# A change to a kernel

A Trainium2 kernel in raw Bass. Each change is traced through the code before it is run; then its result is given, and at the end why.

## The inputs

From the reference program:

~~~python
D_MODEL = 1024
BATCH = 1
SEQ = 1024
DEPTH = 1
DEC_BATCH = 1
DEC_SEQ = 32
PAST_LEN = 2048
CHUNK = 64
HEAD_DIM = 64
N_SB_HEADS = 8
N_SWA_HEADS = 8
N_SWA_KV_HEADS = 2
SWA_GROUP = N_SWA_HEADS // N_SWA_KV_HEADS
WINDOW = 128
N_BAND = WINDOW // CHUNK + 1
SB_BLOCK = 128
SB_WIDTH = N_SB_HEADS * HEAD_DIM
SWA_WIDTH = N_SWA_HEADS * HEAD_DIM
SWA_KV_WIDTH = N_SWA_KV_HEADS * HEAD_DIM
MIX_WIDTH = SB_WIDTH + SWA_WIDTH
IN_WIDTH = 3 * SB_WIDTH + SWA_WIDTH + 2 * SWA_KV_WIDTH
SPLITS = (SB_WIDTH, 2 * SB_WIDTH, 3 * SB_WIDTH, 3 * SB_WIDTH + SWA_WIDTH,
          3 * SB_WIDTH + SWA_WIDTH + SWA_KV_WIDTH)
N_KEYS = 128
N_EXPERTS = N_KEYS * N_KEYS
N_PEER_HEADS = 8
PEER_QUERY_DIM = 256
PEER_HALF = PEER_QUERY_DIM // 2
PEER_TOPK = 16
PEER_BLOCK = 128
RMS_EPS = 1e-6
kernel_name = 'stickbreak_swa_peer_streaming_step'
_drawn_inputs = setup_inputs
def setup_inputs(seed: int = 0) -> dict:
    key = jax.random.key(seed)
    ks = jax.random.split(key, 20)
    def nrm(k, shape, scale):
        return jax.random.normal(k, shape, jnp.float32) * scale
    return {
        'x_prompt': nrm(ks[0], (BATCH, SEQ, D_MODEL), 1.0),
        'x_sample': nrm(ks[1], (DEC_BATCH, DEC_SEQ, D_MODEL), 1.0),
        'cache_sb_k': nrm(ks[2], (DEPTH, DEC_BATCH, PAST_LEN, N_SB_HEADS, HEAD_DIM), 1.0),
        'cache_sb_v': nrm(ks[3], (DEPTH, DEC_BATCH, PAST_LEN, N_SB_HEADS, HEAD_DIM), 1.0),
        'cache_swa_k': nrm(ks[4], (DEPTH, DEC_BATCH, WINDOW, N_SWA_KV_HEADS, HEAD_DIM), 1.0),
        'cache_swa_v': nrm(ks[5], (DEPTH, DEC_BATCH, WINDOW, N_SWA_KV_HEADS, HEAD_DIM), 1.0),
        'norm_mix': 1.0 + nrm(ks[6], (DEPTH, D_MODEL), 0.1),
        'w_in': nrm(ks[7], (DEPTH, D_MODEL, IN_WIDTH), D_MODEL ** -0.5),
        'swa_sinks': nrm(ks[8], (DEPTH, N_SWA_HEADS), 1.0),
        'norm_sb_out': 1.0 + nrm(ks[9], (DEPTH, SB_WIDTH), 0.1),
        'norm_swa_out': 1.0 + nrm(ks[10], (DEPTH, SWA_WIDTH), 0.1),
        'w_out': nrm(ks[11], (DEPTH, MIX_WIDTH, D_MODEL), MIX_WIDTH ** -0.5),
        'norm_ffn': 1.0 + nrm(ks[12], (DEPTH, D_MODEL), 0.1),
        'w_peer_q': nrm(ks[13], (DEPTH, D_MODEL, N_PEER_HEADS * PEER_QUERY_DIM), D_MODEL ** -0.5),
        'peer_keys_1': nrm(ks[14], (DEPTH, N_KEYS, PEER_HALF), PEER_HALF ** -0.5),
        'peer_keys_2': nrm(ks[15], (DEPTH, N_KEYS, PEER_HALF), PEER_HALF ** -0.5),
        'peer_u': nrm(ks[16], (DEPTH, N_EXPERTS, D_MODEL), D_MODEL ** -0.5),
        'peer_v': nrm(ks[17], (DEPTH, N_EXPERTS, D_MODEL), 0.5),
        'norm_final': 1.0 + nrm(ks[18], (D_MODEL,), 0.1),
    }
def setup_inputs(seed=0):
    import zlib
    import numpy as np
    out = dict(_drawn_inputs(seed))
    spreads = {}
    factors = {}
    for name, (base, spread) in spreads.items():
        noise = np.random.default_rng([zlib.crc32(name.encode()), seed]).standard_normal(out[name].shape)
        drawn = base * np.exp(spread * noise) if base else spread * noise
        out[name] = __import__('jax').numpy.asarray(drawn.astype(out[name].dtype))
    for name, factor in factors.items():
        out[name] = (out[name] * factor).astype(out[name].dtype)
    return out
~~~

## The kernel

This version passes the check below. Parts that the changes do not touch are left out, as marked.

~~~python
from contextlib import ExitStack
import numpy as np
import concourse.bass as bass
from concourse import mybir
ALU = mybir.AluOpType
ACT = mybir.ActivationFunctionType
AXX = mybir.AxisListType.X
F32 = mybir.dt.float32
U32 = mybir.dt.uint32
P = 128
DM = 1024
DK = DM // P
SEQ = 1024
NT = SEQ // P
TS = 32
TOK = SEQ + TS
# ... lines 17 to 26 left out
PH = 8
TOPK = 16
# ... lines 29 to 31 left out
SCALE = HD ** -0.5
MASKED = -1e30
LOWEST = -3.0e38
PAIR_ROWS = [(a, TOPK // (a + 1)) for a in range(TOPK)]
# ... lines 36 to 41 stand in the diff
    before = (s[:, None] < s[None, :]).astype(np.float32)
    c = {
        "ident": np.eye(P, dtype=np.float32),
        "neg_suffix": -suffix,
        "neg_ones": -np.ones((P, P), np.float32),
        "visible": before,
        "hidden": np.tile((1 - before) * np.float32(MASKED), (1, 4)).astype(np.float32),
        "rank_iota": np.tile(np.arange(NCAND, dtype=np.float32), (P, 1)),
    }
    slopes = (2.0 ** (-8.0 * np.arange(1, NH + 1, dtype=np.float32) / NH)).astype(np.float32)
    q, k = np.arange(P), np.arange(2 * P) - P
    dist = np.abs(q[:, None] - k[None, :]).astype(np.float32)
    lo = (q // CHUNK) * CHUNK - WIN
    seen = (k[None, :] >= lo[:, None]) & (k[None, :] < lo[:, None] + WIN + CHUNK)
    bias = np.where(seen[:, None, :], -slopes[None, :, None] * dist[:, None, :], MASKED)
    first = np.where((k >= 0)[None, None, :], bias, MASKED)
# ... lines 58 to 63 stand in the diff
    nc.scalar.activation(work, mean, ACT.Ln)
    act.drain()
    return nc.scalar.activation(out, work, ACT.Exp, scale=-0.5)
def rsqrt_newton(nc, dve, mean, guess, work, out):
    nc.vector.tensor_tensor(work, guess, guess, ALU.mult)
    dve.drain()
    nc.vector.tensor_tensor(work, work, mean, ALU.mult)
    dve.drain()
    nc.vector.tensor_scalar(work, work, -0.5, 1.5, ALU.mult, ALU.add)
    dve.drain()
    return nc.vector.tensor_tensor(out, work, guess, ALU.mult)
def hold(engine, sem, value):
    engine.wait_ge(sem, value)
    engine.nop(nofuse=True)
# ... lines 78 to 81 left out
def projection_phase(nc, io):
    with ExitStack() as ctx:
        sb = lambda name, shape: ctx.enter_context(nc.sbuf_tensor(name, shape, F32))
        ps = lambda name, shape: ctx.enter_context(nc.psum_tensor(name, shape, F32))
        sem = lambda name: ctx.enter_context(nc.semaphore(name))
        ident = sb("p1_ident", [P, P])
        g_mix = sb("g_mix", [P, DK])
        x_in = sb("x_in", [P, 2, DM])
        squares = sb("squares", [P, 2, DM])
        stat = sb("p1_stat", [P, 2, 6])
        xnT = sb("xnT", [P, DK, TOK])
# ... lines 93 to 132 left out
        def _(sp):
            sp.dma_start(ident[:], io["ident"]).then_inc(s_const, 16)
            sp.dma_start(g_mix[:], io["norm_mix"].rearrange("o (k p) -> p (o k)", p=P),
                         allow_slow_non_contiguous=True).then_inc(s_const, 16)
            def load_x(t, s, pair, rows):
                sp.wait_ge(s_xnT, t + 1)
                src = io["x_prompt"][bass.ds(t * P, P), :] if rows == P else io["x_sample"]
                sp.dma_start(x_in[0:rows, s, :], src).then_inc(s_x[s], 16)
            tiles(sp, load_x)
            def load_w(c, s):
                src = io["w_in"].rearrange("(k p) n -> p k n", p=P)[:, :, bass.ds(c * P, P)]
                sp.dma_start(w[:, s, :, :], src).then_inc(s_w[s], 16)
            load_w(0, 0)
            load_w(1, 1)
            with sp.Fori(0, C_END // 2 - 1) as pair:
                for s in range(2):
                    sp.wait_ge(s_mm, pair * 2 + (s + 1))
                    load_w(pair * 2 + (s + 2), s)
        @block.scalar
        def _(act):
            act.preload_act_table_set("natural_log_exp_and_others")
            def square(t, s, pair, rows):
                act.wait_ge(s_x[s], (pair + 1) * 16)
# ... lines 156 to 161 left out
            act.sem_inc(s_evA, 2)
            def evacuate(c, s, pair, kv, lo):
                act.wait_ge(s_mm, c + 1)
                act.wait_ge(s_st[s], pair * 16)
                act.wait_ge(s_tr, {C_QSB: 2, C_QSW: 10, C_KVSW: 10}[lo] if kv is None or lo == C_KVSW else kv + 1)
                scale = SCALE if kv is None else 1.0
                nc.scalar.activation(stage[:, s, 0:512], acc[s][:, 0:512], ACT.Copy, scale=scale)
                nc.scalar.activation(stage[:, s, SEQ:TOK], acc[s][:, 1024:1024 + TS], ACT.Copy,
                                     scale=scale).then_inc(s_evA, 1)
            columns(act, [evacuate])
        @block.vector
        def _(dve):
            dve.sem_inc(s_xnT, 2)
            dve.wait_ge(s_const, 32)
            def normalise(t, s, pair, rows):
                dve.wait_ge(s_sq, t + 1)
                nc.vector.tensor_scalar(stat[0:rows, s, 1:2], stat[0:rows, s, 0:1], 1.0 / DM, EPS,
                                        ALU.mult, ALU.add).then_inc(s_mean, 1)
# ... lines 180 to 187 left out
                src = acc[s][:, 0:DM].rearrange("p (k t) -> p k t", k=DK)[:, :, 0:rows]
# ... lines 189 to 192 left out
            def evacuate(c, s, pair, kv, lo):
# ... lines 194 to 196 left out
                nc.vector.tensor_scalar(stage[:, s, 512:1024], acc[s][:, 512:1024],
                                        SCALE if kv is None else 1.0, None, ALU.mult).then_inc(s_evD, 1)
            def natural(c, s, pair, kv, lo):
# ... lines 200 to 202 left out
                dve.wait_ge(s_ns[s], (pair - lo // 2) * 32 if lo == C_KV else (C_QSW - C_KV) // 2 * 32)
                nc.vector.tensor_copy(nat[:, s, 0:NT, :], turn[:].rearrange("p (t n) -> p t n", t=NT))
                nc.vector.tensor_copy(nat[0:TS, s, NT, :], acc[s][0:TS, 1152:1280]).then_inc(s_nat, 1)
            columns(dve, [evacuate, natural])
        @block.tensor
        def _(pe):
# ... lines 209 to 217 left out
            pe.sem_inc(s_tr, 2)
            pe.wait_ge(s_xnT, 2 + NT + 1)
            def project(c, s, pair, kv, lo):
                pe.wait_ge(s_w[s], (pair + 1) * 16)
# ... lines 222 to 233 left out
            def turn_natural(c, s, pair, kv, lo):
# ... lines 235 to 241 left out
                nc.tensor.transpose(acc[s][0:TS, 1152:1280], stage[:, s, SEQ:TOK], ident[:]).then_inc(s_tr, 1)
            columns(pe, [project, turn_natural])
        @block.gpsimd
        def _(pool):
# ... lines 246 to 249 left out
            def store_natural(c, s, pair, kv, lo):
# ... lines 251 to 254 left out
                pool.dma_start(io["nat"][0:SEQ, col].rearrange("(t p) n -> p t n", p=P),
                               nat[:, s, 0:NT, :]).then_inc(s_ns[s], 16)
                pool.dma_start(io["nat"][SEQ:TOK, col], nat[0:TS, s, NT, :]).then_inc(s_ns[s], 16)
# ... lines 258 to 261 left out
def attention_phase(nc, io):
    with ExitStack() as ctx:
        sb = lambda name, shape: ctx.enter_context(nc.sbuf_tensor("at_" + name, shape, F32))
        ps = lambda name, shape: ctx.enter_context(nc.psum_tensor("at_" + name, shape, F32))
        sem = lambda name: ctx.enter_context(nc.semaphore(name))
        ident = sb("ident", [P, P])
# ... lines 268 to 296 left out
        xnT = sb("xnT_sb", [P, DK, P])
# ... lines 298 to 309 left out
        z = ps("z", [P, 4 * 512])
        o_sb = ps("o_sb", [P, 512])
        wide = ps("wide", [P, 1024])
        o_sw = ps("o_sw", [P, 512])
# ... lines 314 to 320 stand in the diff
            step(0, True)
            with engine.Fori(1, NT) as t:
                step(t, False)
        def key_blocks(engine, t, first, n, diagonal, earlier):
            def one(step, j):
                step(engine.snap(n), t, j)
                engine.reg_add(n, n, 1)
            one(diagonal, t)
            if not first:
                with engine.Fori(0, t) as back:
# ... lines 331 to 336 left out
        def _(sync):
# ... lines 338 to 344 left out
            for dst, src in loads:
                sync.dma_start(dst, src).then_inc(S["const"], 16)
            for k0, g in ((0, "norm_sb_out"), (4, "norm_swa_out")):
                sync.dma_start(g_out[:, k0:k0 + 4], io[g].rearrange("o (k p) -> p (o k)", p=P),
                               allow_slow_non_contiguous=True).then_inc(S["const"], 16)
            sync.wait_ge(S["zeroed"], 4)
            n = counter(sync)
            def load_k(n, t, j):
                hold(sync, S["z"], n + 1)
                j = tile_index(nc, j)
                src = io["projT"][4:8, :, bass.ds(j * P, P)].rearrange("c p t -> p c t")
                sync.dma_start(kT[:], src).then_inc(S["k"], 16)
            def tile(t, first):
                hold(sync, S["z"], sync.snap(n) + 1)
                for half in range(2):
                    rows = slice(half * HD, (half + 1) * HD)
                    src = io["projT"][0:4, rows, bass.ds(t * P, P)].rearrange("c p t -> p c t")
                    sync.dma_start(q_pad[rows, :, half, :], src).then_inc(S["q"], 16)
                hold(sync, S["q"], (t + 1) * 32)
                key_blocks(sync, t, first, n, load_k, load_k)
            tiles(sync, tile)
            load_k(sync.snap(n), 0, 0)
            def group(g):
                base = (3 - g) * 512
                hold(sync, S["ckT"], g * 2)
                sync.dma_start(cache_k[:], io["cache_sb_k"][bass.ds(base, 512), :].rearrange(
                    "(b s) c -> s b c", s=P)).then_inc(S["ck"], 16)
                hold(sync, S["cpv"], g + 1)
                sync.dma_start(cache_v[:], io["cache_sb_v"][bass.ds(base, 512), :].rearrange(
                    "(b s) c -> s b c", s=P)).then_inc(S["cv"], 16)
# ... lines 375 to 388 left out
            ):
                sync.dma_start(dst, src).then_inc(S["copies"], 16)
            sync.wait_ge(S["copies"], 160)
        @block.gpsimd
        def _(pool):
# ... lines 394 to 397 left out
            def load_v(n, t, j):
                hold(pool, S["pv"], n + 1)
                j = tile_index(nc, j)
                pool.dma_start(v_blk[:], io["nat"][bass.ds(j * P, P), SBW:2 * SBW]).then_inc(S["v"], 16)
            def load_halves(dst, c, t0, n_tok, sem):
                for half in range(2):
                    rows = slice(half * HD, (half + 1) * HD)
                    pool.dma_start(dst[rows, :, half, :], io["projT"][c:c + 4, rows, bass.ds(t0, n_tok)].rearrange(
                        "c p t -> p c t")).then_inc(sem, 16)
            def load_kw(dst, col, t0, n_tok, sem):
                for half in range(2):
                    rows = slice(half * HD, (half + 1) * HD)
                    pool.dma_start(dst[rows, :, col:col + n_tok], io["projT"][C_KVSW, :, bass.ds(t0, n_tok)].rearrange(
                        "(n d) t -> d n t", d=HD)).then_inc(sem, 16)
            def stores(t, rows, tokens):
                hold(pool, S["h"], t + 1)
                pool.dma_start(io["h"][tokens, :], h[0:rows, :]).then_inc(S["h_out"], 16)
# ... lines 415 to 422 stand in the diff
                load_halves(qw_pad, C_QSW, t * P, P, S["sw_in"])
                if first:
                    load_kw(kw, 0, 0, P, S["sw_in"])
                    load_kw(kw, P, 0, P, S["sw_in"])
                else:
                    load_kw(kw, 0, t * P - P, 2 * P, S["sw_in"])
                hold(pool, S["pvw"], t * 2)
                for b in range(2):
                    row = t * P + (b - 1) * P if not (first and b == 0) else 0
                    pool.dma_start(vw[:, b, :], io["nat"][bass.ds(row, P), 1152:1280]).then_inc(S["sw_in"], 16)
                hold(pool, S["h"], t)
                pool.dma_start(x_res[:], io["x_prompt"][bass.ds(t * P, P), :]).then_inc(S["x_in"], 16)
                key_blocks(pool, t, first, n, load_v, load_v)
                if first:
                    hold(pool, S["nm"], 2)
                    pool.dma_start(alibi[:].rearrange("p h k -> p (h k)"), io["alibi"][1]).then_inc(S["bias"], 16)
                stores(t, P, bass.ds(t * P, P))
# ... lines 440 to 451 left out
            pool.dma_start(x_res[0:TS, :], io["x_sample"]).then_inc(S["x_in"], 16)
# ... lines 453 to 457 left out
        def _(act):
            act.preload_act_table_set("natural_log_exp_and_others")
            n = counter(act)
            def softplus_part(src, ready, ready_n, done):
                hold(act, ready, ready_n)
                nc.scalar.activation(soft[0:src.shape[0], 0:src.shape[1]], src, ACT.Abs)
                act.drain()
                view = soft[0:src.shape[0], 0:src.shape[1]]
                nc.scalar.activation(view, view, ACT.Exp, scale=-1.0)
                act.drain()
                nc.scalar.activation(view, view, ACT.Ln, bias=1.0).then_inc(done, 1)
            def pair(n, t, j):
# ... lines 470 to 474 left out
            def window(u, f, rows, keys):
# ... lines 476 to 482 left out
                turned = wide[:].rearrange("p (k t) -> p k t", k=DK)
                if rows == P:
                    nc.scalar.activation(win_pT[:], turned, ACT.Copy).then_inc(S["pTe"], 1)
                else:
                    nc.scalar.activation(win_pT[:, 0:DK:2, 0:rows], turned[:, 0:DK:2, 0:rows], ACT.Copy)
                    nc.scalar.activation(win_pT[0:TS, 1:DK:2, 0:rows], turned[0:TS, 1:DK:2, 0:rows],
                                         ACT.Copy).then_inc(S["pTe"], 1)
            def tail(t, rows):
# ... lines 491 to 497 left out
                nc.scalar.activation(merged[0:rows, 0:512], o_sb[0:rows, :], ACT.Copy,
                                     scale=stat[0:rows, 5, 0:1]).then_inc(S["mA"], 1)
                act.wait_ge(S["h"], t + 1)
                nc.scalar.activation(junk[0:rows, :], h[0:rows, :], ACT.Square,
                                     accum_out=stat[0:rows, 0, 0:1]).then_inc(S["ssh"], 1)
                act.wait_ge(S["meanh"], t + 1)
                rsqrt_guess(nc, act, stat[0:rows, 1, 0:1], stat[0:rows, 2, 0:1],
# ... lines 505 to 514 stand in the diff
                    window(t * 2 + f, f, P, 2 * P)
                tail(t, P)
            tiles(act, tile)
            softplus_part(z[0:TS, 0:256], S["cz"], 1, S["cln"])
            act.wait_ge(S["ctri"], 1)
            nc.scalar.activation(probs[0:TS, 0:256], z[0:TS, 0:256], ACT.Exp).then_inc(S["ca"], 1)
            with act.Fori(1, 5) as g:
                act.wait_ge(S["tk"], g * 2 - 1)
                act.wait_ge(S["cz"], g)
                nc.scalar.activation(cache_kT[:, 0:2, :, :].rearrange("p b m s -> p (b m s)"), z[:, 1024:2048],
                                     ACT.Copy).then_inc(S["ckT"], 1)
                softplus_part(z[:, 0:1024], S["cz"], g + 1, S["cln"])
                act.wait_ge(S["ctri"], g + 1)
                act.wait_ge(S["cpv"], g)
                nc.scalar.activation(probs[:], z[:, 0:1024], ACT.Exp).then_inc(S["ca"], 1)
            act.wait_ge(S["kws_turn"], 1)
            act.wait_ge(S["qs_in"], N_QS * 16)
            nc.scalar.activation(kws[:, :, 0:WIN], wide[:, 0:256].rearrange("p (n s) -> p n s", n=2),
                                 ACT.Copy).then_inc(S["kws_copied"], 1)
# ... lines 534 to 537 left out
        def _(dve):
            dve.wait_ge(S["const"], 12 * 16)
# ... lines 540 to 544 left out
            def diagonal(n, t, j):
# ... lines 546 to 550 left out
                dve.drain()
                view = sp[:].rearrange("p (h q) -> p h q", h=NH)
                nc.vector.tensor_tensor(view, view, visible[:].unsqueeze(1).broadcast_to([P, NH, P]),
                                        ALU.mult).then_inc(S["sp"], 1)
            def earlier(n, t, j):
                dve.wait_ge(S["tri"], n + 1)
                nc.vector.tensor_tensor(later[:], later[:], sp[:], ALU.add)
                dve.drain()
                dve.wait_ge(S["ln"], n + 1)
                nc.vector.scalar_tensor_tensor(sp[:], z[:, bass.ds((n % 2) * 1024, 1024)], 0.0, soft[:],
                                               ALU.max, ALU.add).then_inc(S["sp"], 1)
            def window(u, f, rows, keys, bias):
                dve.wait_ge(S["zs"], u + 1)
                dve.wait_ge(S["tp"], u)
                scores = win_s[0:rows, :, 0:keys]
                nc.vector.tensor_tensor(scores, wide[0:rows, :].rearrange("p (h k) -> p h k", h=4)[:, :, 0:keys],
                                        bias, ALU.add)
                dve.drain()
                nc.vector.tensor_reduce(win[0:rows, 0, :], scores, AXX, ALU.max)
                dve.drain()
                nc.vector.tensor_tensor(win[0:rows, 1, :], win[0:rows, 0, :], sinks[0:rows, 4 * f:4 * f + 4], ALU.max)
                dve.drain()
                nc.vector.tensor_tensor(win[0:rows, 3, :], sinks[0:rows, 4 * f:4 * f + 4], win[0:rows, 1, :],
                                        ALU.subtract)
                nc.vector.tensor_scalar(win[0:rows, 2, :], win[0:rows, 1, :], -1.0, None, ALU.mult).then_inc(S["nm"], 1)
                dve.wait_ge(S["p"], u + 1)
                nc.vector.tensor_tensor(win[0:rows, 4, :], win[0:rows, 4, :], win[0:rows, 5, :], ALU.add)
                dve.drain()
                nc.vector.reciprocal(rden[0:rows, 4 * f:4 * f + 4], win[0:rows, 4, :])
            def tail(t, rows):
                hold(dve, S["pvw"], t * 2 + 2)
                hold(dve, S["pv"] if rows == P else S["cpv"], dve.snap(n) + 1 if rows == P else 5)
                dve.drain()
                nc.vector.tensor_tensor(
                    merged[0:rows, 512:1024].rearrange("p (h d) -> p h d", h=NH),
                    o_sw[0:rows, :].rearrange("p (h d) -> p h d", h=NH),
                    rden[0:rows, :].unsqueeze(2).broadcast_to([rows, NH, HD]), ALU.mult).then_inc(S["msw"], 1)
                dve.wait_ge(S["ssq"], t + 1)
                nc.vector.tensor_scalar(stat[0:rows, 1, :], stat[0:rows, 0, :], 1.0 / 512, EPS,
                                        ALU.mult, ALU.add).then_inc(S["mean2"], 1)
                dve.wait_ge(S["guess2"], t + 1)
                rsqrt_newton(nc, dve, stat[0:rows, 1, :], stat[0:rows, 3, :], stat[0:rows, 4, :], stat[0:rows, 5, :])
                dve.drain()
                nc.vector.tensor_scalar(merged[0:rows, 512:1024], merged[0:rows, 512:1024], stat[0:rows, 5, 1:2],
                                        None, ALU.mult).then_inc(S["mB"], 1)
                dve.wait_ge(S["tm"], t + 1)
                nc.vector.tensor_tensor(mergedT[:, :, 0:rows],
                                        wide[:].rearrange("p (k t) -> p k t", k=DK)[:, :, 0:rows],
                                        g_out[:].unsqueeze(2).broadcast_to([P, DK, rows]), ALU.mult).then_inc(S["mTe"], 1)
                dve.wait_ge(S["op"], t + 1)
                dve.wait_ge(S["x_in"], t * 16 + 16)
                dve.wait_ge(S["h_out"], t * 16)
                nc.vector.tensor_tensor(h[0:rows, :], wide[0:rows, :], x_res[0:rows, :], ALU.add).then_inc(S["h"], 1)
                dve.wait_ge(S["ssh"], t + 1)
                nc.vector.tensor_scalar(stat[0:rows, 1, 0:1], stat[0:rows, 0, 0:1], 1.0 / DM, EPS,
                                        ALU.mult, ALU.add).then_inc(S["meanh"], 1)
# ... lines 607 to 609 left out
                dve.drain()
                dve.wait_ge(S["xn_out"], t * 16)
                nc.vector.scalar_tensor_tensor(xn[0:rows, :], h[0:rows, :], stat[0:rows, 5, 0:1], g_ffn[0:rows, :],
                                               ALU.mult, ALU.mult).then_inc(S["xn"], 1)
            def tile(t, first):
                key_blocks(dve, t, first, n, diagonal, earlier)
                if not first:
                    dve.wait_ge(S["bias"], 16)
                for f in range(2):
# ... lines 619 to 626 stand in the diff
            nc.vector.scalar_tensor_tensor(sp[0:TS, 0:256], z[0:TS, 0:256], 0.0, soft[0:TS, 0:256], ALU.max, ALU.add)
            dve.drain()
            view = sp[0:TS, 0:256].rearrange("p (h q) -> p h q", h=NH)
            own = visible[0:TS, 0:TS].unsqueeze(1).broadcast_to([TS, NH, TS])
            nc.vector.tensor_tensor(view, view, own, ALU.mult).then_inc(S["csp"], 1)
            dve.drain()
            nc.vector.tensor_copy(later[0:TS, 0:256], sp[0:TS, 0:256])
            dve.drain()
            with dve.Fori(1, 5) as g:
                dve.wait_ge(S["tk"], g * 2)
                dve.wait_ge(S["cz"], g)
                nc.vector.tensor_copy(cache_kT[:, 2:4, :, :].rearrange("p b m s -> p (b m s)"),
                                      wide[:]).then_inc(S["ckT"], 1)
                dve.wait_ge(S["ctri"], g)
                dve.wait_ge(S["cln"], g + 1)
                nc.vector.scalar_tensor_tensor(sp[:], z[:, 0:1024], 0.0, soft[:], ALU.max, ALU.add).then_inc(S["csp"], 1)
                hold(dve, S["ctri"], g + 1)
                for b in range(4):
                    dve.drain()
                    nc.vector.tensor_tensor(later[:, 0:256], later[:, 0:256], sp[:, b * 256:(b + 1) * 256], ALU.add)
                dve.drain()
# ... lines 648 to 651 left out
        def _(pe):
            pe.wait_ge(S["const"], 12 * 16)
            n = counter(pe)
            def scores(n):
# ... lines 656 to 661 left out
            def pair(n, diagonal):
# ... lines 663 to 724 left out
            for name in ("z", "tri", "pv"):
                pe.sem_inc(S[name], 1)
            scores(0)
            def tile(t, first):
                key_blocks(pe, t, first, n, lambda n, t, j: pair(n, True), lambda n, t, j: pair(n, False))
                pe.wait_ge(S["sw_in"], 8 * 16 if first else t * 96 + 128)
                pe.wait_ge(S["xTe"], t)
                for f in range(2):
                    window(t * 2 + f, f, P, (P, P), qw_pad, kw, vw)
                tail(t, P)
# ... lines 735 to 740 left out
            last.then_inc(S["cz"], 1)
            pe.wait_ge(S["csp"], 1)
# ... lines 743 to 748 left out
            last.then_inc(S["ctri"], 1)
            pe.wait_ge(S["ca"], 1)
# ... lines 751 to 754 left out
            last.then_inc(S["cpv"], 1)
            with pe.Fori(1, 5) as g:
                pe.wait_ge(S["ck"], g * 16)
                for b in range(4):
                    dst = z[:, 1024 + b * 512:1536 + b * 512] if b < 2 else wide[:, (b - 2) * 512:(b - 1) * 512]
                    for m in range(4):
                        last = nc.tensor.transpose(dst[:, m * P:(m + 1) * P], cache_k[:, b, m * P:(m + 1) * P], ident[:])
                    if b % 2:
                        last.then_inc(S["tk"], 1)
                pe.wait_ge(S["ckT"], g * 2)
# ... lines 765 to 769 left out
                last.then_inc(S["cz"], 1)
                pe.wait_ge(S["csp"], g + 1)
# ... lines 772 to 780 left out
                last.then_inc(S["ctri"], 1)
                pe.wait_ge(S["ca"], g + 1)
                pe.wait_ge(S["cv"], g * 16)
# ... lines 784 to 789 left out
                last.then_inc(S["cpv"], 1)
            for kv in range(2):
                last = nc.tensor.transpose(wide[:, kv * P:(kv + 1) * P],
                                           kws_in[:, kv, :, :].rearrange("p a d -> p (a d)"), ident[:])
            last.then_inc(S["kws_turn"], 1)
            pe.wait_ge(S["kws_copied"], 1)
            for f in range(2):
                window(NT * 2 + f, f, TS, (WIN, TS), qws_pad, kws, vws)
            tail(NT, TS)
def expert_phase(nc, io):
    with ExitStack() as ctx:
        def sb(name, shape, dt=F32):
            return ctx.enter_context(nc.sbuf_tensor("ex_" + name, shape, dt))
# ... lines 803 to 808 stand in the diff
        keys = sb("keys", [P, 2, QH])
        keysT = sb("keysT", [P, 2, NKEY])
        xT = sb("xT", [P, DK, P])
        q = sb("q", [P, 2 * QH])
        qT = sb("qT", [P, 2, P])
        cut = sb("cut", [P, 2, NKEY])
        val = sb("val", [P, 2, TOPK])
        ind = sb("ind", [P, 2, TOPK], U32)
        indf = sb("indf", [P, 2, TOPK])
        row = sb("row", [P, TOPK])
        cand = sb("cand", [P, 2, NCAND])
        cand_cut = sb("cand_cut", [P, NCAND])
        best = sb("best", [P, TOPK])
        pos = sb("pos", [P, TOPK], U32)
        posf = sb("posf", [P, TOPK])
        pick = sb("pick", [P, TOPK, NCAND])
        idxf = sb("idxf", [P, TOPK])
        gate = sb("gate", [P, TOPK])
        soft = sb("soft", [P, 3])
        idx_all = sb("idx_all", [P, (NT + 1) * SLOTS], U32)
        gate_all = sb("gate_all", [P, (NT + 1) * SLOTS])
        idx = sb("idx", [P, 2, TOPK], U32)
        u_row = sb("u_row", [P, RING, DM])
        v_row = sb("v_row", [P, RING, DM])
        hid = sb("hid", [P, 2, TOPK])
        act_hid = sb("act_hid", [P, 2, TOPK])
        weight = sb("weight", [P, 2, TOPK])
        diag = sb("diag", [P, 2, TOPK, P])
        x_tok = sb("x_tok", [P, DM])
        h = sb("h", [P, DM])
        y = sb("y", [P, DM])
        y_out = sb("y_out", [P, DM])
        stat = sb("stat", [P, 6])
        y_acc = ps("y_acc", [P, DM])
        x_ps = ps("x_ps", [P, DM])
        q_ps = ps("q_ps", [P, 512])
        qT_ps = ps("qT_ps", [P, 512])
        s_ps = ps("s_ps", [P, 512])
        names = """idx const keys_turn keys_copied xT q qe qt qTe scores best gate_exp routed
                   dot gelu weight diag vmm x_in x_ps h_in y_zero y squares mean guess y_out y_stored""".split()
        S = {n: sem(n) for n in names}
        S_U = [sem(f"u_row{i}") for i in range(RING)]
        S_V = [sem(f"v_row{i}") for i in range(RING)]
        DOT0 = RING
        VMM0 = RING + TOPK
# ... lines 854 to 868 stand in the diff
                sync.dma_start(dst, src).then_inc(S["const"], 16)
            def load_xT(t):
                hold(sync, S["q"], t * PH)
# ... lines 872 to 878 stand in the diff
                sync.dma_start(h[0:rows, :], io["h"][tokens, :]).then_inc(S["h_in"], 16)
            def store(t, rows, dst):
                hold(sync, S["y_out"], t + 1)
                sync.dma_start(dst, y_out[0:rows, :]).then_inc(S["y_stored"], 16)
# ... lines 883 to 887 left out
            with sync.Fori(1, NT) as t:
                load_x(t, P, bass.ds(t * P, P))
                load_xT(t + 1)
                store(t - 1, P, prompt[bass.ds(t * P - P, P), :])
                load_h(t, P, bass.ds(t * P, P))
            load_x(NT, TS, slice(SEQ, TOK))
            store(NT - 1, P, prompt[SEQ - P:SEQ, :])
            load_h(NT, TS, slice(SEQ, TOK))
            store(NT, TS, io["y_sample"].rearrange("a t d -> (a t) d"))
# ... lines 897 to 916 stand in the diff
            def route_queries(m):
                act.wait_ge(S["q"], m + 1)
                nc.scalar.activation(q[:], q_ps[:, 0:2 * QH], ACT.Copy).then_inc(S["qe"], 1)
                act.wait_ge(S["qt"], m + 1)
                nc.scalar.activation(qT[:].rearrange("p f t -> p (f t)"), qT_ps[:, 0:2 * P],
                                     ACT.Copy).then_inc(S["qTe"], 1)
            def route_gates(m):
                act.wait_ge(S["best"], m + 1)
                nc.scalar.activation(gate[:], best[:], ACT.Exp, bias=soft[:, 0:1],
                                     accum_out=soft[:, 1:2]).then_inc(S["gate_exp"], 1)
            act.sem_inc(S["qe"], 1)
            act.wait_ge(S["keys_turn"], 1)
            nc.scalar.activation(keysT[:].rearrange("p f n -> p (f n)"), qT_ps[:, 0:2 * NKEY],
                                 ACT.Copy).then_inc(S["keys_copied"], 1)
# ... lines 931 to 955 stand in the diff
                act.wait_ge(S["mean"], t + 1)
                rsqrt_guess(nc, act, stat[0:rows, 1:2], stat[0:rows, 2:3], stat[0:rows, 3:4]).then_inc(S["guess"], 1)
            tiles(act, tile)
        @block.vector
# ... lines 960 to 966 stand in the diff
                dve.drain()
                for v, r, o, w in zip(values, rest, out, where):
                    nc.vector.max_index(w[:, 0:8], o[:, 0:8], v)
                    nc.vector.match_replace(r, o[:, 0:8], v, LOWEST)
                dve.drain()
                for r, o in zip(rest, out):
                    nc.vector.max(o[:, 8:16], r)
                dve.drain()
                for r, o, w in zip(rest, out, where):
                    nc.vector.max_index(w[:, 8:16], o[:, 8:16], r)
                dve.drain()
            def route(m):
# ... lines 979 to 982 left out
                dve.drain()
                nc.vector.tensor_scalar(row[:], indf[:, 0, :], float(NKEY), None, ALU.mult)
                dve.drain()
# ... lines 986 to 996 left out
                dve.drain()
                top16([cand[:, 0, :]], [cand_cut[:]], [best], [pos])
                nc.vector.tensor_scalar(soft[:, 0:1], best[:, 0:1], -1.0, None, ALU.mult).then_inc(S["best"], 1)
                nc.vector.tensor_copy(posf[:], pos[:])
                dve.drain()
# ... lines 1002 to 1004 left out
                dve.drain()
                nc.vector.tensor_tensor(pick[:], pick[:], cand[:, 1, :].unsqueeze(1).broadcast_to(full), ALU.mult)
                dve.drain()
                nc.vector.tensor_reduce(idxf[:], pick[:], AXX, ALU.add)
                dve.drain()
                nc.vector.tensor_copy(idx_all[:, bass.ds(m * TOPK, TOPK)], idxf[:])
                dve.wait_ge(S["gate_exp"], m + 1)
                nc.vector.reciprocal(soft[:, 2:3], soft[:, 1:2])
                dve.drain()
                nc.vector.tensor_scalar(gate_all[:, bass.ds(m * TOPK, TOPK)], gate[:], soft[:, 2:3], None,
# ... lines 1015 to 1038 stand in the diff
                dve.wait_ge(S["squares"], t + 1)
                nc.vector.tensor_scalar(stat[0:rows, 1:2], stat[0:rows, 0:1], 1.0 / DM, EPS,
                                        ALU.mult, ALU.add).then_inc(S["mean"], 1)
                dve.wait_ge(S["guess"], t + 1)
                rsqrt_newton(nc, dve, stat[0:rows, 1:2], stat[0:rows, 3:4], stat[0:rows, 4:5], stat[0:rows, 5:6])
                dve.drain()
                nc.vector.scalar_tensor_tensor(y_out[0:rows, :], y[0:rows, :], stat[0:rows, 5:6], g_final[0:rows, :],
                                               ALU.mult, ALU.mult).then_inc(S["y_out"], 1)
            tiles(dve, tile)
# ... lines 1048 to 1054 stand in the diff
            pe.wait_ge(S["keys_copied"], 1)
            def route(m, t, head):
                pe.wait_ge(S["xT"], t * 16 + 16)
                pe.wait_ge(S["qe"], m + 1)
                for k in range(DK):
                    last = nc.tensor.matmul(q_ps[:, 0:2 * QH], xT[:, k, :], w_q[:, k, bass.ds(head * 2 * QH, 2 * QH)],
                                            start=(k == 0), stop=(k == DK - 1))
                last.then_inc(S["q"], 1)
                pe.wait_ge(S["qe"], m + 2)
                for f in range(2):
                    last = nc.tensor.transpose(qT_ps[:, f * P:(f + 1) * P], q[:, f * QH:(f + 1) * QH], ident[:])
                last.then_inc(S["qt"], 1)
                pe.wait_ge(S["qTe"], m + 1)
                pe.wait_ge(S["routed"], m + 1)
                for f in range(2):
                    last = nc.tensor.matmul(s_ps[:, f * NKEY:(f + 1) * NKEY], qT[:, f, :], keysT[:, f, :],
                                            start=True, stop=True)
# ... lines 1072 to 1092 stand in the diff
    "y_prompt": (1, SEQ, DM), "y_sample": (1, TS, DM),
    "sb_k_prompt": (1, 1, SEQ, NH, HD), "sb_v_prompt": (1, 1, SEQ, NH, HD),
    "swa_k_prompt": (1, 1, WIN, 2, HD), "swa_v_prompt": (1, 1, WIN, 2, HD),
    "sb_k_sample": (1, 1, TS, NH, HD), "sb_v_sample": (1, 1, TS, NH, HD),
# ... lines 1097 to 1116 left out
def kernel(**inputs):
# ... lines 1118 to 1121 left out
    io = {n: nc.dram_tensor(n, a.shape, F32, kind="ExternalInput").ap() for n, a in arrays.items()}
    for n, shape in OUTPUTS.items():
        io[n] = nc.dram_tensor(f"out_{n}", shape, F32, kind="ExternalOutput").ap()
    for n, shape in SCRATCH.items():
        io[n] = nc.dram_tensor(f"scratch_{n}", shape, F32, kind="Internal").ap()
# ... lines 1127 to 1130 left out
~~~

## The check

Each version is built for the chip and then run in the instruction-level simulator with its race detector on. The run must end, and the outputs must be finite and agree with the reference within bounds. A version can fail by a data race, a semaphore race, a deadlock, NaN or inf, wrong values, a read of memory that it has not written, or a refusal by the build. The simulator fills memory that was never written with NaN and refuses most reads of bytes that still belong to an earlier tile.

## Change 1, to the kernel above

~~~diff
--- before.py
+++ after.py
@@ -36,6 +36,8 @@
 NCAND = sum(n for _, n in PAIR_ROWS)
 RING = 8
 SLOTS = PH * TOPK
+COPIES = P // TS
+PART = TOPK // COPIES
 def constants():
     s = np.arange(P)
     suffix = (s[:, None] >= s[None, :]).astype(np.float32)
@@ -58,6 +60,7 @@
     c["alibi"] = np.stack([first, bias]).astype(np.float32).reshape(2, P, NH * 2 * P)
     qs, ks = np.arange(TS), np.arange(WIN + TS) - WIN
     dist = np.abs(qs[:, None] - ks[None, :]).astype(np.float32)
+    c["fold"] = np.tile(np.eye(TS, dtype=np.float32), (P // TS, 1))
     c["alibi_sample"] = (-slopes[None, :, None] * dist[:, None, :]).astype(np.float32).reshape(TS, -1)
     return c
 def rsqrt_guess(nc, act, mean, work, out):
@@ -314,7 +317,7 @@
         names = """const zeroed q qs_in k v vs_in ks_in z ln sp tri a pv sw_in bias
                    zs nm p tp pTe pvw msw ssq mean2 guess2 mA mB tm mTe op h ssh meanh guessh
                    xn tx xTe x_in h_out xn_out xT_out
-                   ck cv tk ckT cz cln csp ctri ca cpv kws_turn kws_copied copies xT_zero""".split()
+                   ck cv tk ckT cz cln csp ctri ca cpv kws_turn kws_copied copies""".split()
         S = {n: sem("a_" + n) for n in names}
         block = ctx.enter_context(nc.Block())
         def tiles(engine, step):
@@ -415,8 +418,6 @@
                 hold(pool, S["xn"], t + 1)
                 pool.dma_start(io["xn2"][tokens, :], xn[0:rows, :]).then_inc(S["xn_out"], 16)
                 hold(pool, S["xTe"], t + 1)
-                if rows < P:
-                    hold(pool, S["xT_zero"], 1)
                 pool.dma_start(io["xn2T"][t, :, :], xnT[:].rearrange("p k t -> p (k t)")).then_inc(S["xT_out"], 16)
             def tile(t, first):
                 hold(pool, S["zs"], t * 2)
@@ -505,10 +506,13 @@
                             stat[0:rows, 3, 0:1]).then_inc(S["guessh"], 1)
                 act.wait_ge(S["tx"], t + 1)
                 act.wait_ge(S["xT_out"], t * 16)
-                if rows < P:
-                    act.wait_ge(S["xT_zero"], 1)
-                nc.scalar.activation(xnT[:, :, 0:rows], wide[:].rearrange("p (k t) -> p k t", k=DK)[:, :, 0:rows],
-                                     ACT.Copy).then_inc(S["xTe"], 1)
+                turned = wide[:].rearrange("p (k t) -> p k t", k=DK)[:, :, 0:rows]
+                if rows == P:
+                    nc.scalar.activation(xnT[:], turned, ACT.Copy).then_inc(S["xTe"], 1)
+                else:
+                    nc.scalar.activation(xnT[:].rearrange("p k (c t) -> p k c t", c=COPIES),
+                                         turned.unsqueeze(2).broadcast_to([P, DK, COPIES, TS]),
+                                         ACT.Copy).then_inc(S["xTe"], 1)
             def tile(t, first):
                 key_blocks(act, t, first, n, pair, pair)
                 for f in range(2):
@@ -619,8 +623,6 @@
                     window(t * 2 + f, f, P, 2 * P, alibi[:, 4 * f:4 * f + 4, :])
                 tail(t, P)
             tiles(dve, tile)
-            dve.wait_ge(S["xT_out"], NT * 16)
-            nc.vector.memset(xnT[:], 0.0).then_inc(S["xT_zero"], 1)
             nc.vector.memset(later[:], 0.0)
             dve.drain()
             dve.wait_ge(S["cln"], 1)
@@ -803,6 +805,7 @@
         ps = lambda name, shape: ctx.enter_context(nc.psum_tensor("ex_" + name, shape, F32))
         sem = lambda name: ctx.enter_context(nc.semaphore("e_" + name))
         ident = sb("ident", [P, P])
+        fold = sb("fold", [P, TS])
         iota = sb("iota", [P, NCAND])
         g_final = sb("g_final", [P, DM])
         w_q = sb("w_q", [P, DK, PH * 2 * QH])
@@ -854,15 +857,24 @@
         block = ctx.enter_context(nc.Block())
         def tiles(engine, tile):
             with engine.Fori(0, NT) as t:
-                tile(t, P, True)
-            tile(NT, TS, False)
-        def units(engine, t, unit):
-            with engine.Fori(0, PH // 2) as pair:
+                tile(t, P)
+            tile(NT, TS)
+        def units(engine, t, rows, unit):
+            if rows == P:
+                with engine.Fori(0, PH // 2) as pair:
+                    for e in range(2):
+                        unit(t * PH + pair * 2 + e, e, pair * 2 + e)
+            else:
                 for e in range(2):
-                    unit(t * PH + pair * 2 + e, e, pair * 2 + e)
+                    unit(t * PH + e, e, None)
+        def share(table, e, c):
+            per_head = table[c * TS:(c + 1) * TS, NT * SLOTS:].rearrange("p (h k) -> p h k", h=PH)
+            return per_head[:, 4 * e:4 * e + 4, c * PART:(c + 1) * PART]
+        def shared(table, e, c):
+            return table[c * TS:(c + 1) * TS, e, :].rearrange("p (h k) -> p h k", h=4)
         @block.sync
         def _(sync):
-            for dst, src in ((ident[:], io["ident"]), (iota[:], io["rank_iota"]),
+            for dst, src in ((ident[:], io["ident"]), (fold[:], io["fold"]), (iota[:], io["rank_iota"]),
                              (g_final[:], io["norm_final"].partition_broadcast(P)),
                              (keys[:, 0, :], io["peer_keys_1"]), (keys[:, 1, :], io["peer_keys_2"]),
                              (w_q[:], io["w_peer_q"].rearrange("(k p) n -> p k n", p=P))):
@@ -872,7 +884,8 @@
                 sync.dma_start(xT[:].rearrange("p k t -> p (k t)"), io["xn2T"][t, :, :]).then_inc(S["xT"], 16)
             def load_x(t, rows, tokens):
                 hold(sync, S["x_ps"], t)
-                sync.dma_start(x_tok[0:rows, :], io["xn2"][tokens, :]).then_inc(S["x_in"], 16)
+                for first in range(0, P, rows):
+                    sync.dma_start(x_tok[first:first + rows, :], io["xn2"][tokens, :]).then_inc(S["x_in"], 16)
             def load_h(t, rows, tokens):
                 if not isinstance(t, int) or t > 0:
                     hold(sync, S["y_stored"], t * 16)
@@ -897,20 +910,26 @@
             sync.wait_ge(S["y_stored"], (NT + 1) * 16)
         @block.gpsimd
         def _(pool):
-            def tile(t, rows, routes):
+            def tile(t, rows):
                 def unit(u, e, head):
-                    hold(pool, S["routed"], u + 2)
-                    nc.gpsimd.tensor_copy(idx[0:rows, e, :], idx_all[0:rows, bass.ds(u * TOPK, TOPK)]).then_inc(S["idx"], 1)
-                    hold(pool, S["idx"], u + 1)
+                    if rows == P:
+                        hold(pool, S["routed"], u + 2)
+                        nc.gpsimd.tensor_copy(idx[:, e, :], idx_all[:, bass.ds(u * TOPK, TOPK)]).then_inc(S["idx"], 1)
+                        hold(pool, S["idx"], u + 1)
+                    else:
+                        hold(pool, S["routed"], (NT + 1) * PH + 1)
+                        for c in range(COPIES):
+                            nc.gpsimd.tensor_copy(shared(idx, e, c), share(idx_all, e, c)).then_inc(S["idx"], 1)
+                        hold(pool, S["idx"], NT * PH + (e + 1) * COPIES)
                     for table, ring, landed, free, credits in (("peer_u", u_row, S_U, "dot", DOT0),
                                                                ("peer_v", v_row, S_V, "vmm", VMM0)):
                         for k in range(TOPK):
                             hold(pool, S[free], u * TOPK + (k + 1 + credits - RING))
                             pool.indirect_dma_start(
-                                ring[0:rows, k % RING, :], None, io[table],
-                                bass.IndirectOffsetOnAxis(ap=idx[0:rows, e, k:k + 1], axis=0),
+                                ring[:, k % RING, :], None, io[table],
+                                bass.IndirectOffsetOnAxis(ap=idx[:, e, k:k + 1], axis=0),
                             ).then_inc(landed[k % RING], 16)
-                units(pool, t, unit)
+                units(pool, t, rows, unit)
             tiles(pool, tile)
         @block.scalar
         def _(act):
@@ -931,25 +950,25 @@
             with act.Fori(0, PH) as head:
                 route_queries(head)
                 route_gates(head)
-            def tile(t, rows, routes):
-                act.wait_ge(S["x_in"], t * 16 + 16)
+            def tile(t, rows):
+                act.wait_ge(S["x_in"], t * 16 + (16 if rows == P else 16 * COPIES))
                 act.wait_ge(S["dot"], t * SLOTS + DOT0)
-                nc.scalar.activation(x_ps[0:rows, :], x_tok[0:rows, :], ACT.Copy).then_inc(S["x_ps"], 1)
+                nc.scalar.activation(x_ps[:], x_tok[:], ACT.Copy).then_inc(S["x_ps"], 1)
                 def unit(u, e, head):
-                    if routes:
+                    if rows == P:
                         route_queries(u + PH)
                     act.wait_ge(S["dot"], u * TOPK + (TOPK + DOT0))
-                    nc.scalar.activation(act_hid[0:rows, e, :], hid[0:rows, e, :], ACT.Gelu).then_inc(S["gelu"], 1)
+                    nc.scalar.activation(act_hid[:, e, :], hid[:, e, :], ACT.Gelu).then_inc(S["gelu"], 1)
                     act.wait_ge(S["vmm"], u * TOPK + (VMM0 - TOPK))
                     act.wait_ge(S["weight"], u + 1)
                     for k in range(TOPK):
-                        made = nc.scalar.activation(diag[0:rows, e, k, 0:rows], ident[0:rows, 0:rows], ACT.Copy,
-                                                    scale=weight[0:rows, e, k:k + 1])
+                        made = nc.scalar.activation(diag[:, e, k, 0:rows], (ident if rows == P else fold)[:], ACT.Copy,
+                                                    scale=weight[:, e, k:k + 1])
                         if k % 4 == 3:
                             made.then_inc(S["diag"], 1)
-                    if routes:
+                    if rows == P:
                         route_gates(u + PH)
-                units(act, t, unit)
+                units(act, t, rows, unit)
                 act.wait_ge(S["y"], t + 1)
                 nc.scalar.activation(y_out[0:rows, :], y[0:rows, :], ACT.Square,
                                      accum_out=stat[0:rows, 0:1]).then_inc(S["squares"], 1)
@@ -960,7 +979,7 @@
         def _(dve):
             dve.sem_inc(S["dot"], DOT0)
             dve.sem_inc(S["routed"], 1)
-            dve.wait_ge(S["const"], 6 * 16)
+            dve.wait_ge(S["const"], 7 * 16)
             def top16(values, rest, out, where):
                 for v, o in zip(values, out):
                     nc.vector.max(o[:, 0:8], v)
@@ -1015,24 +1034,31 @@
                                         ALU.mult).then_inc(S["routed"], 1)
             with dve.Fori(0, PH) as head:
                 route(head)
-            def tile(t, rows, routes):
+            def tile(t, rows):
                 dve.drain()
                 nc.vector.memset(y_acc[0:rows, :], 0.0).then_inc(S["y_zero"], 1)
                 hold(dve, S["x_ps"], t + 1)
                 def unit(u, e, head):
                     for k in range(TOPK):
                         dve.wait_ge(S_U[k % RING], u * 32 + (k // RING + 1) * 16)
-                        slot = u_row[0:rows, k % RING, :]
-                        nc.vector.tensor_tensor_reduce(slot, slot, x_ps[0:rows, :], 1.0, 0.0, ALU.mult, ALU.add,
-                                                       hid[0:rows, e, k:k + 1]).then_inc(S["dot"], 1)
+                        slot = u_row[:, k % RING, :]
+                        nc.vector.tensor_tensor_reduce(slot, slot, x_ps[:], 1.0, 0.0, ALU.mult, ALU.add,
+                                                       hid[:, e, k:k + 1]).then_inc(S["dot"], 1)
                     hold(dve, S["gelu"], u + 1)
-                    nc.vector.tensor_tensor(weight[0:rows, e, :], act_hid[0:rows, e, :],
-                                            gate_all[0:rows, bass.ds(u * TOPK, TOPK)], ALU.mult).then_inc(S["weight"], 1)
-                    if routes:
+                    if rows == P:
+                        nc.vector.tensor_tensor(weight[:, e, :], act_hid[:, e, :],
+                                                gate_all[:, bass.ds(u * TOPK, TOPK)], ALU.mult).then_inc(S["weight"], 1)
+                    else:
+                        for c in range(COPIES):
+                            nc.vector.tensor_tensor(shared(weight, e, c), shared(act_hid, e, c),
+                                                    share(gate_all, e, c), ALU.mult)
+                        dve.drain()
+                        dve.sem_inc(S["weight"], 1)
+                    if rows == P:
                         route(u + PH)
-                units(dve, t, unit)
+                units(dve, t, rows, unit)
                 dve.wait_ge(S["h_in"], t * 16 + 16)
-                dve.wait_ge(S["vmm"], t * SLOTS + (SLOTS + VMM0))
+                dve.wait_ge(S["vmm"], t * SLOTS + ((SLOTS if rows == P else 2 * TOPK) + VMM0))
                 nc.vector.tensor_tensor(y[0:rows, :], y_acc[0:rows, :], h[0:rows, :], ALU.add)
                 dve.drain()
                 dve.sem_inc(S["y"], 1)
@@ -1048,7 +1074,7 @@
         @block.tensor
         def _(pe):
             pe.sem_inc(S["vmm"], VMM0)
-            pe.wait_ge(S["const"], 6 * 16)
+            pe.wait_ge(S["const"], 7 * 16)
             for f in range(2):
                 last = nc.tensor.transpose(qT_ps[:, f * NKEY:(f + 1) * NKEY], keys[:, f, :], ident[:])
             last.then_inc(S["keys_turn"], 1)
@@ -1072,21 +1098,21 @@
                 last.then_inc(S["scores"], 1)
             with pe.Fori(0, PH) as head:
                 route(head, 0, head)
-            def tile(t, rows, routes):
+            def tile(t, rows):
                 hold(pe, S["y_zero"], t + 1)
                 def unit(u, e, head):
-                    if routes:
+                    if rows == P:
                         route(u + PH, t + 1, head)
                     for k in range(TOPK):
                         if k % 4 == 0:
                             pe.wait_ge(S["diag"], u * 4 + (k // 4 + 1))
-                        (pe.wait_ge if rows == P else lambda *a: hold(pe, *a))(S_V[k % RING], u * 32 + (k // RING + 1) * 16)
+                        pe.wait_ge(S_V[k % RING], u * 32 + (k // RING + 1) * 16)
                         for b in range(2):
-                            last = nc.tensor.matmul(y_acc[0:rows, b * 512:(b + 1) * 512], diag[0:rows, e, k, 0:rows],
-                                                    v_row[0:rows, k % RING, b * 512:(b + 1) * 512],
+                            last = nc.tensor.matmul(y_acc[0:rows, b * 512:(b + 1) * 512], diag[:, e, k, 0:rows],
+                                                    v_row[:, k % RING, b * 512:(b + 1) * 512],
                                                     start=False, stop=True, skip_group_check=True)
                         last.then_inc(S["vmm"], 1)
-                units(pe, t, unit)
+                units(pe, t, rows, unit)
             tiles(pe, tile)
 PHASES = [projection_phase, attention_phase, expert_phase]
 OUTPUTS = {
~~~

### Trace

1. Hunks in order.
 - Module: `COPIES` = 128//32 = 4 and `PART` = 16//4 = 4.
 - Constants: `c["fold"]`, four stacked 32x32 identities, [128, 32].
 - Attention: `xT_zero` loses its name, pool hold, ACT wait and DVE memset of `xnT`, and DVE loses `wait_ge(S["xT_out"], NT * 16)`.
 - Attention ACT: the last tile writes `xnT` as four copies of 32 columns, read from PSUM `wide`.
 - Expert: new SBUF `fold`, a seventh const DMA, and waits of 7*16.
 - `units` gives two units for the last tile; `share` and `shared` are new views.
 - `load_x` issues four DMAs for the last tile.
 - Pool: four index copies per unit and 128-partition gathers.
 - ACT: `x_ps`, gelu and diag at 128 partitions, with `fold` for the last tile.
 - DVE: 128-partition dots, four weight products, drain plus `sem_inc`, and a new `vmm` total.
 - PE: K = 128 in the last tile; `hold` on `S_V` becomes a plain wait.

2. The removed memset: who fills `xnT` before its store? Output `p k (c t)` is [128, 8, 4, 32], and the input has steps 128, 0, 1 over the same counts. That is a partition dim plus three free dims on ACT reading PSUM, which ACT may do. All 1024 columns are written. ACT waits `xT_out` >= 8*16 first, so the store of tile 7 has read its bytes. Pool stores after `hold(pool, S["xTe"], t + 1)` = 9. The input only touches columns 0:32 of each 128 group, the same ones as before.

3. What else hung on the DVE wait for `xT_out`? The next instruction is `memset(later[:], 0.0)`. PE reads `later` inside its pairs. DVE `tail(7)` held `pv` >= n+1, one initial credit plus all n pairs, so every pair has finished through its pv matmuls. `later` is free.

4. Could the same wait have protected `wide`? PE overwrites `wide` in cache group 1. Before that it passes `pe.wait_ge(S["csp"], 1)`. DVE gives csp after `wait_ge(S["cln"], 1)`, and ACT gives cln from `softplus_part`, issued after the tile-7 read of `wide`. ACT's queue is strict FIFO, so that read is over when cln fires. PE also waits `ca` >= 1. The ordering survives without the removed line.

5. SBUF of the expert phase: `w_q` 65536, the rings 65536, diag 16384, the four [P, DM] work rows 16384, `g_final` and `xT` 8192, `idx_all` and `gate_all` 9216, and roughly 11 KB of small tensors including `fold`'s 128. The total is about 192 KB in decimal bytes (near 192,300), against about 212,992 usable. It fits.

6. Who orders ACT's read of `fold`? Sync increments const seven times. PE waits 112 and then raises `keys_turn`; ACT waits `keys_turn` before anything in its tiles. Seven loads times 16 is 112, so no partial count can satisfy the waits printed. The lines that put constants into `arrays` are left out.

7. `load_x(NT, 32)`: `hold(sync, S["x_ps"], 8)` comes first, so ACT has passed `x_in` >= 128 and read `x_tok`. Four DMAs write rows 0, 32, 64 and 96 upward and bring `x_in` to 192. ACT waits 8*16 + 64 = 192, the full total, so sharing the semaphore does no harm. The copy to `x_ps[:]` also needs `dot` >= 1024 + 8, i.e. all 1024 earlier dots, whose readers are thereby done.

8. Slot mapping. `idx_all[.., 1024:]` is 128 wide, viewed [32, 8, 16]; `share` takes [32, 4, 4]: heads 4e..4e+3, ranks 4c..4c+3. `shared` is 16 wide, viewed [32, 4, 4]. Shapes match. Over c = 0..3 and e = 0, 1 that gives 4*4*4*2 = 128 distinct slots per token, each once. Partition 32c+j needs token j's routing: `xn2T[8]` has four equal column groups and `route(64..71)` works per partition on all 128, so each group holds token j's ranks. Near ties could only matter if equal columns gave unequal results, and nothing printed suggests that.

9. Pool counts. `routed` begins at 1, gains 8 in the prologue and 64 in tiles 0..7: 73. The hold is (8+1)*8+1 = 73, reached exactly. `idx` is 64 after unit 63; the holds ask 64+4 = 68 and 64+8 = 72, and four copies each meet them. This completion hold also covers the warning about Q7 cores. Are old gathers still reading `idx[:, 0]`? Unit 63's last v hold is `vmm` >= 1008+16+16 = 1040, minus 24 credits = 1016 real products, beyond unit 62's last at 1008. The u side: `dot` >= 1024, minus 8 = 1016. Closed. For unit 65, unit 64's last holds cover unit 63 likewise.

10. Can the stricter routed hold stall? Routing 71 needs PE scores, which PE issues before unit 63's matmuls, ACT `route_queries(71)` before gelu, and `route_gates(71)` after diag 63. That diag waits weight 64, which DVE gives before `route(71)`. Everything needed for unit 63 was gathered already or is issued in pool unit 63, before this hold. No cycle.

11. Unit 64, DVE: `S_U` waits are 2048+16 for k 0..7 and 2048+32 for k 8..15; each ring slot lands twice per unit, so the counts continue. Unit 65 ends at 2112. u and v gathers fill all 128 partitions, so full reads meet written rows. ACT waits `dot` 1024+24 = 1048: 1040 real, all of unit 64.

12. Weights: `hold(dve, S["gelu"], 65)` covers `act_hid`, and by ACT FIFO also its reads of `weight[:, 0]` in unit 62. Both SBUF inputs of each product start in quadrant c, so no cross-quadrant pair arises. `gate_all` was last written in route(71); the tile's opening `dve.drain()` separates it. Is one `sem_inc` an early signal? The preceding `dve.drain()` empties the engine, so all four products are done. weight reaches 65, then 66, as ACT asks.

13. Diag: ACT waits `vmm` 1032, 1008 real, so unit 62 has released half 0. `fold` times weight gives diag[32c+j, j]; the K=128 product sums the four copies into row j. lhsT [128, 32], rhs [128, 512], out [32, 512]: legal, one bank each.

14. PE: was the removed `hold` needed? The matmul reads `v_row` right after the `S_V` wait, the same form as in full tiles, and now with all four row groups in both. Each wait counts 16 per completed gather. `y_acc` is zeroed on rows 0:32 and no matmul starts a group, so accumulate and overwrite agree. `diag` counts go 257..260, then 261..264. The final wait is 1024+32+24 = 1080 = 24 credits + 1056 products: exact.

15. Late gathers: v gather k = 8 of unit 64 needs `vmm` real 1017+8 = 1025, the first product of unit 64. It depends on u gathers issued earlier, so it proceeds. Static wait values up to 2112 appear; the Trainium skill does not state a limit on them.

16. Weighing: no fault followed to an end. The riskiest new access is pool's four-part write of `idx` followed by 128-row gathers, closed by `hold(pool, S["idx"], NT * PH + (e + 1) * COPIES)` and the routed hold at 73. Residual doubt lies in unseen array setup and the dropped PE hold. The forecast is a pass.

Verdict before the run: it passes the check (chance of passing: 88 in 100).

### Result

The version failed with a data race.

~~~text
RaceCondition: Serialization hazard (Pool instruction with Q7 core 2 reading SBUF partitions 32-47 then Pool instruction with Q7 core 0 reading SBUF partitions 32-47): the earlier instruction completes at semaphore $211 >= 2048 and engine Pool has only waited for $211 >= 2032 when the current instruction issues; two Q7 cores both reading, or both writing, the same 16 SBUF partitions at the same time can corrupt data and hang the Pool engine (seen on trn2 hardware). Make the Pool engine wait for the earlier instruction's completion before it issues the current one.
Earlier instruction:
I-3203 :  PL DMACopy out=[dt.float32@ex_v_row_set:[[8192, 128], [1, 1024]]] in=[dt.float32@peer_v_set:[[1024, 16384], [1, 1024]], dt.uint32@ex_idx_set+24:[[32, 128], [1, 1]], R[Pool_last_index_3201]] queue=qPoolDynamic mode=Copy oob_is_err=True cce_op=AluOpType.bypass single_packet=False ant_dge_precooked=False  update:S[e_v_row0]+=16
Current instruction:
I-3260 :  PL TensorCopy out=[dt.uint32@ex_idx_set+1024:[[32, 32], [1, 16]]] in=[dt.uint32@ex_idx_all_set+37892:[[1152, 32], [16, 4], [1, 4]]]  update:S[e_idx]++1
~~~

## Trying a fix

The current instruction is unit 64's `c = 1` index copy. It starts at partition 32, so core 0 reads partitions 32-47. The earlier one is unit 63's v gather `k = 8`: `ex_idx_set+24` is half 1, column 8, whose core 2 reads those partitions. That gather brings `e_v_row0` to 63*32 + 32 = 2048. Pool's last v hold in unit 63 is `vmm` >= 1040, or 1016 real products, through `k = 7`; product 0 waited for 2032. Gathers 8 to 15 remain uncounted. The full-tile copy starts at 0 and keeps cores aligned; change 1's quarter copies through `shared(idx, e, c)` do not. Step 9 closed only buffer reuse. Pool must wait for every prior v product before the copies, in unit 65 too. One `vmm` hold covers all eight rings.

~~~diff
--- before.py
+++ after.py
@@ -919,4 +919,5 @@
                     else:
                         hold(pool, S["routed"], (NT + 1) * PH + 1)
+                        hold(pool, S["vmm"], u * TOPK + VMM0)
                         for c in range(COPIES):
                             nc.gpsimd.tensor_copy(shared(idx, e, c), share(idx_all, e, c)).then_inc(S["idx"], 1)
~~~

The hold asks 1048, then 1064: all 1024, then 1040 real products. Each product follows its `S_V` wait, so every earlier v gather has completed; the weights behind the products cover the u gathers. Those products need no later Pool instruction, so no cycle appears. The four copies use different partitions, and the `idx` hold separates them from the next gathers. Remaining risk is a fault in the last tile's later units that this race hid. Chance of passing: 88 in 100.

The patched version passed the check.

The run confirms that the `vmm` hold closes the reported race, and units 64 and 65 then pass; nothing was run on a chip. It cures the fault and keeps the change. "Pool must wait for every prior v product" overstates: completed gathers suffice, as would holds on all eight semaphores of `S_V`. The try also counts all quarter copies as misaligned, but the copy with `c = 0` starts at partition 0 and keeps its cores; only those with `c` above 0 need the wait. Each last-tile unit's copies and first u gathers give up their overlap with the previous unit's last eight v products. The hold for unit 65 was not tested alone.

## Why change 1 failed

In a Pool compute instruction the Q7 cores are counted from the operand's start partition, so a shifted start gives a group of 16 partitions to another core, whichever tensors are involved. The message applies this rule and reports corruption and a Pool hang seen on trn2, so a chip is at risk when the two overlap. Before the change, the index copies and the gathers' index operands started at partition 0, so each partition kept its core.

The trace in hindsight. Step 9 went wrong. It said "This completion hold also covers the warning about Q7 cores" and otherwise asked about old gathers only whether they still read `idx[:, 0]`. The hold on `idx` comes after the four copies and protects the gathers that follow. It does nothing for a copy issued behind unfinished gathers of the unit before.

The step did not work out which core serves each partition once `table[c * TS:(c + 1) * TS, ...]` starts Pool operands at 32, 64 and 96. It looked for conflicts over the same buffer, and two reads of different tensors escaped it.

"For unit 65, unit 64's last holds cover unit 63 likewise" settles overwriting only. Without the new hold, the `e = 1` copies with `c` above 0 would stand behind unit 64's gathers in the same way (not run). The patched version's hold stands ahead of the copies in both units.

Step 16 named this access as the riskiest but closed it with the same holds.

To carry over. When the start partition of a Pool compute instruction's operand changes, work out which Q7 core serves each group of 16 partitions, there and in the Pool instructions around it. Where two of them both read, or both write, one group through different cores, check that the earlier, an indirect gather included, is proved complete before the later issues, even if the tensors differ.
